# A change to a kernel

A Trainium2 kernel in raw Bass. Each change is traced through the code before it is run; then its result is given, and at the end why.

## The inputs

From the reference program:

~~~python
D_MODEL = 1024
BATCH = 1
SEQ = 1024
DEPTH = 1
CHUNK = 64
NORM_EPS = 1e-6
ROPE_THETA = 500000.0
HEAD_DIM = 64
ATT_HEADS = (D_MODEL // 2) // HEAD_DIM
ATT_KV_HEADS = ATT_HEADS // 4
Q_PER_KV = ATT_HEADS // ATT_KV_HEADS
ATT_ROT_DIM = HEAD_DIM // 4
IDX_HEADS = 8
IDX_DIM = 32
IDX_ROT_DIM = IDX_DIM // 4
TOPK_MAX = 256
Q_BLOCK = 128
ATT_WIDTH = ATT_HEADS * HEAD_DIM
MLSTM_HEAD_DIM = 128
MLSTM_HEADS = (D_MODEL // 2) // MLSTM_HEAD_DIM
MLSTM_WIDTH = MLSTM_HEADS * MLSTM_HEAD_DIM
CONV_WIDTH = 4
MIX_WIDTH = ATT_WIDTH + MLSTM_WIDTH
PROJ_SIZES = (
    ATT_WIDTH,
    ATT_KV_HEADS * HEAD_DIM,
    ATT_KV_HEADS * HEAD_DIM,
    IDX_HEADS * IDX_DIM,
    IDX_DIM,
    IDX_HEADS,
    MLSTM_WIDTH,
    MLSTM_WIDTH,
    MLSTM_WIDTH,
    MLSTM_HEADS,
    MLSTM_HEADS,
    MLSTM_WIDTH,
)
PROJ_WIDTH = sum(PROJ_SIZES)
N_EXPERTS = 32
TOP_K = 4
EXPERT_DIM = D_MODEL
SWIGLU_ALPHA = 1.702
SWIGLU_LIMIT = 7.0
EXPERT_BLOCK = 128
_drawn_inputs = setup_inputs
def setup_inputs(seed: int = 0) -> dict:
    key = jax.random.key(seed)
    ks = jax.random.split(key, 20)
    def nrm(k, shape, scale):
        return jax.random.normal(k, shape, jnp.float32) * scale
    return {
        'x': nrm(ks[0], (BATCH, SEQ, D_MODEL), 1.0),
        'mix_norm_w': 1.0 + nrm(ks[1], (DEPTH, D_MODEL), 0.02),
        'w_in': nrm(ks[2], (DEPTH, D_MODEL, PROJ_WIDTH), D_MODEL ** -0.5),
        'conv_w': nrm(ks[3], (DEPTH, CONV_WIDTH, 2 * MLSTM_WIDTH), CONV_WIDTH ** -0.5),
        'conv_b': nrm(ks[4], (DEPTH, 2 * MLSTM_WIDTH), 0.02),
        'igate_b': nrm(ks[5], (DEPTH, MLSTM_HEADS), 0.1),
        'fgate_b': 3.0 + nrm(ks[6], (DEPTH, MLSTM_HEADS), 0.5),
        'mlstm_norm_w': 1.0 + nrm(ks[7], (DEPTH, MLSTM_WIDTH), 0.02),
        'w_out': nrm(ks[8], (DEPTH, MIX_WIDTH, D_MODEL), MIX_WIDTH ** -0.5),
        'ffn_norm_w': 1.0 + nrm(ks[9], (DEPTH, D_MODEL), 0.02),
        'router_w': nrm(ks[10], (DEPTH, D_MODEL, N_EXPERTS), D_MODEL ** -0.5),
        'router_b': nrm(ks[11], (DEPTH, N_EXPERTS), 0.01),
        'w_gate_up': nrm(ks[12], (DEPTH, N_EXPERTS, D_MODEL, 2 * EXPERT_DIM), D_MODEL ** -0.5),
        'b_gate_up': nrm(ks[13], (DEPTH, N_EXPERTS, 2 * EXPERT_DIM), 0.02),
        'w_down': nrm(ks[14], (DEPTH, N_EXPERTS, EXPERT_DIM, D_MODEL), EXPERT_DIM ** -0.5),
        'b_down': nrm(ks[15], (DEPTH, N_EXPERTS, D_MODEL), 0.02),
        'final_norm_w': 1.0 + nrm(ks[16], (D_MODEL,), 0.02),
    }
def setup_inputs(seed=0):
    import zlib
    import numpy as np
    out = dict(_drawn_inputs(seed))
    spreads = {}
    factors = {'igate_b': 8.0, 'b_gate_up': 5.338, 'b_down': 6.181, 'final_norm_w': 2.856}
    for name, (base, spread) in spreads.items():
        noise = np.random.default_rng([zlib.crc32(name.encode()), seed]).standard_normal(out[name].shape)
        drawn = base * np.exp(spread * noise) if base else spread * noise
        out[name] = jnp.asarray(drawn.astype(out[name].dtype))
    for name, factor in factors.items():
        out[name] = (out[name] * factor).astype(out[name].dtype)
    return out
~~~

## The kernel

This version passes the check below. Parts that the changes do not touch are left out, as marked.

~~~python
from contextlib import ExitStack
import numpy as np
import concourse.bass as bass
from concourse import mybir
F32 = mybir.dt.float32
F32R = mybir.dt.float32r
I32 = mybir.dt.int32
U32 = mybir.dt.uint32
ALU = mybir.AluOpType
ACT = mybir.ActivationFunctionType
AX = mybir.AxisListType
P = 128
T = 1024
D = 1024
NT = T // P
KC = D // P
EPS = 1e-6
CHUNK = 64
HEADS, HD, KVH = 8, 64, 2
IH, ID = 8, 32
TOPK = 256
# ... lines 22 to 28 stand in the diff
C_AQ, C_AK, C_AV, C_IQ, C_IK, C_IW = 0, 512, 640, 768, 1024, 1056
C_MQ, C_MK, C_MV, C_MI, C_MF, C_MO = 1064, 1576, 2088, 2600, 2604, 2608
NEG = -1.0e30
GONE = -3.0e38
LARGE = 16
MAIN, OVER = P, P // 4
GROUPS = P // OVER
NLMAX = E
ROW_S, ROW_L, ROW_X = 0, LARGE, 2 * LARGE
ROW_O = ROW_X + NLMAX + 2
# ... lines 39 to 53 stand in the diff
    parts, at = [], 0
    def put(name, a):
        nonlocal at
        full = np.zeros((P, a.shape[1]), np.float32)
        full[: a.shape[0]] = a
# ... lines 59 to 62 left out
    put("ident", np.eye(P, dtype=np.float32))
# ... lines 64 to 68 left out
    def swap(period, half):
        m = np.zeros((P, P), np.float32)
        for base in range(0, P, period):
            for a in range(half):
                m[base + a + half, base + a] = -1.0
                m[base + a, base + a + half] = 1.0
        return m
    put("swap_q", swap(HD, HD // 8))
    put("swap_i", swap(ID, ID // 8))
# ... lines 78 to 99 left out
def unused_slots():
    spare = T + np.arange(P, dtype=np.float32)[:, None]
    slot = np.tile(np.arange(MAIN, dtype=np.float32), (P, 1))
    tok = np.arange(NT)[None, :] * P + np.arange(P)[:, None] - T
    part = np.arange(P)[:, None]
# ... lines 105 to 113 left out
QUARTERS = 4
# ... lines 115 to 124 left out
class Semaphores:
    def __init__(self, sem):
# ... lines 127 to 137 left out
        self.a_hthi = sem("a_hthi")
        self.v_rcp = sem("v_rcp")
        self.v_xn = sem("v_xn")
        self.v_htlo = sem("v_htlo")
        self.p_ht = sem("p_ht")
        self.a_whi = sem("a_whi")
        self.g_wlo = sem("g_wlo")
        self.p_ft = sem("p_ft")
        self.a_ev = sem("a_ev")
        self.g_zero = sem("g_zero")
# ... lines 148 to 150 left out
        self.v_ra = sem("v_ra")
        self.a_iqhi = sem("a_iqhi")
        self.v_iqlo = sem("v_iqlo")
        self.a_gate = sem("a_gate")
        self.v_gate = sem("v_gate")
        self.g_stack = sem("g_stack")
        self.p_iwt = sem("p_iwt")
        self.a_iwt = sem("a_iwt")
        self.p_is = sem("p_is")
        self.a_relu = sem("a_relu")
        self.v_score = sem("v_score")
# ... lines 162 to 164 left out
        self.v_mcol = sem("v_mcol")
        self.a_mexp = sem("a_mexp")
        self.p_decay = sem("p_decay")
        self.a_decay = sem("a_decay")
        self.p_rq = sem("p_rq")
        self.a_rq = sem("a_rq")
        self.g_rq = sem("g_rq")
        self.p_vt = sem("p_vt")
        self.a_vt = sem("a_vt")
# ... lines 174 to 274 left out
def build(nc, I, out):
    def scratch(name, shape, dt):
        return nc.dram_tensor(name, shape, dt, kind="Internal").ap()
    with ExitStack() as ctx:
# ... lines 279 to 282 left out
        def at(name, offset, shape, dt=F32):
            n = 4 * int(np.prod(shape[1:]))
            assert base + offset + n <= limit, (name, offset, n, limit - base)
            used[name] = (offset, offset + n)
            return nc.alloc_sbuf_tensor_at(name, shape, dt, offset=base + offset)
        def sem(name):
            return ctx.enter_context(nc.semaphore(name))
        KB = 1024
# ... lines 291 to 295 left out
        def const(name, p0=0, p1=None, c0=0, c1=None):
            a, rows, w = CONST[name]
            return cst[p0:rows if p1 is None else p1, a + c0:a + (w if c1 is None else c1)]
        ident = const("ident")
# ... lines 300 to 307 left out
        iwc = column(NT * IH).rearrange("p (t h) -> p t h", t=NT)
# ... lines 309 to 312 left out
        mcol = column(NT * 16).rearrange("p (c k h) -> p c k h", c=NT, k=4)
        mexp = column(NT * 12).rearrange("p (c k h) -> p c k h", c=NT, k=3)
        decay = column(MH * NT).rearrange("p (h c) -> p h c", h=MH)
# ... lines 316 to 318 left out
        Q0 = W0 + 24 * KB
# ... lines 320 to 323 left out
        SCW = sum(P * (i + 1) for i in range(2, NT))
        X0 = S0 + 4 * SCW
        G0 = X0 + 12 * KB
        ht_hi = at("ht_hi", H0, [P, KC, T], F32R)
        ht_lo = at("ht_lo", H0 + 32 * KB, [P, KC, T], F32R)
        w_raw = at("w_raw", W0, [P, 2, KC, P])
        w_hi = at("w_hi", W0 + 8 * KB, [P, 2, KC, P], F32R)
        w_lo = at("w_lo", W0 + 16 * KB, [P, 2, KC, P], F32R)
        qt = at("qt", Q0, [P, 4, T])
        kt = at("kt", Q0 + 16 * KB, [P, T])
        vtok = at("vtok", Q0 + 20 * KB, [P, NT, P])
        xt = at("xt", Q0, [P, 2, D])
        xn = at("xn", Q0 + 8 * KB, [P, 2, D])
        wnb = at("wnb", Q0 + 16 * KB, [P, D])
        mqk = at("mqk", M0, [P, 8, T + 4])
        rbuf = at("rbuf", M0, [P, 2, T])
        mvtok = at("mvtok", V0, [P, NT, MH, MD + 1])
        rope_i = at("rope_i", V0, [P, 2, T])
        rtmp = at("rtmp", V0 + 8 * KB, [P, T])
        score = at("score", S0, [P, SCW])
        iqt = at("iqt", X0, [P, 2, T])
        ikt = at("ikt", X0 + 8 * KB, [P, T])
        iq_hi = at("iq_hi", Q0, [P, 2, IH, P], F32R)
        iq_lo = at("iq_lo", Q0 + 8 * KB, [P, 2, IH, P], F32R)
# ... lines 348 to 360 stand in the diff
        cmul = at("cmul", X0 + 8 * KB, [P, T])
        ctmp = at("ctmp", G0 + 4 * KB, [P, T])
        mixt = at("mixt", H0, [P, KC, T])
        HW = MH * (MD + 1)
# ... lines 365 to 372 left out
        m_in = at("m_in", H0 + 32 * KB, [P, MH, MD + 1])
        m_nd = at("m_nd", H0 + 32 * KB + 2080, [P, MH, MD + 1])
        m_up = at("m_up", H0 + 32 * KB + 4160, [P, MH, MD + 1])
        m_n = at("m_n", H0 + 32 * KB + 6240, [P, MH, MD + 1])
        state = at("state", H0 + 32 * KB + 8320, [P, MH, MD + 1])
# ... lines 378 to 385 left out
        wo_hi = at("wo_hi", Q0, [P, KC, D], F32R)
# ... lines 387 to 474 left out
        ps = ctx.enter_context(nc.psum_tensor("ps", [P, 8, 512], F32))
        def pair(b):
            return ps[:, b:b + 2, :].rearrange("p b n -> p (b n)")
        mo_d = scratch("mo_d", (MH, P, T), F32)
# ... lines 479 to 485 left out
        ld_x, ld_w, st_mo = (s.ld_x0, s.ld_x1), (s.ld_w0, s.ld_w1), (s.st_mo0, s.st_mo1)
# ... lines 487 to 499 left out
        def hot_of(n):
            half = NT * TOP // 2
# ... lines 502 to 505 left out
        def _(sp):
            sp.dma_start(cst[:], I["c_const"]).then_inc(s.ld_const, 16)
            sp.dma_start(wnb[:], I["mix_norm_w"][0:1, :].to_broadcast([P, D])).then_inc(s.ld_wn, 16)
            for t in range(NT):
# ... lines 510 to 512 left out
                if t == 1:
                    for f in range(2):
                        for dst, src, w in fts[f]:
                            sp.dma_start(w_raw[:, f % 2, :, dst:dst + w], w_in[:, :, src:src + w]).then_inc(ld_w[f % 2], 16)
# ... lines 517 to 523 left out
                        sp.dma_start(convw[:, f, k:k + 1], I["conv_w"][0, k, f * P:(f + 1) * P].unsqueeze(1)).then_inc(s.ld_small, 16)
                    sp.dma_start(convb[:, f:f + 1], I["conv_b"][0, f * P:(f + 1) * P].unsqueeze(1)).then_inc(s.ld_small, 16)
                for h in range(MH):
                    sp.dma_start(mnw[:, h:h + 1], I["mlstm_norm_w"][0, h * P:(h + 1) * P].unsqueeze(1)).then_inc(s.ld_small, 16)
            for f in range(2, NFT):
# ... lines 529 to 541 stand in the diff
            for c in range(NT):
                if c >= 2:
                    sp.wait_ge(s.g_mix, c - 1)
                sp.dma_start(m_o[:, c % 2, :, :], mo_d[:, :, c * P:(c + 1) * P].rearrange("h p t -> p h t")).then_inc(
                    (s.ld_mo0, s.ld_mo1)[c % 2], 16)
# ... lines 547 to 554 left out
            for t in range(NT + 1):
# ... lines 556 to 559 left out
                if t >= 1:
                    rows = slice((t - 1) * P, t * P)
                    sp.wait_ge(s.v_x2, t)
                    sp.dma_start(x2_d[rows, :], x2[:, (t - 1) % 2, :]).then_inc(st_x[(t - 1) % 2], 16)
                    sp.wait_ge(s.v_h2, t)
                    sp.dma_start(h2_d[rows, :], h2[:, (t - 1) % 2, :]).then_inc(st_h[(t - 1) % 2], 16)
            sp.dma_start(slots[:], I["c_slots"]).then_inc(s.ld_bias, 16)
            for h in range(2):
                rows = slice(E * h, E * h + E)
                sp.dma_start(braw[rows, 0:2 * D], I["b_gate_up"][0, :, :]).then_inc(s.ld_bias, 16)
                sp.dma_start(braw[rows, 2 * D:3 * D], I["b_down"][0, :, :]).then_inc(s.ld_bias, 16)
# ... lines 571 to 573 left out
            def load(u, m, e):
                sp.wait_ge(s.p_pc, u.nth(PIECES, m + 1))
                slot = m % RING
                if m < 8:
                    c0, k0 = D * (m // 2 % 2) + 512 * (m // 4), 4 * (m % 2)
                    src = gu_w[bass.ds(e, 1), :, k0:k0 + 4, c0:c0 + 512].rearrange("o p c n -> (o p) c n")
                    sp.dma_start(gu_piece(e_raw, slot), src).then_inc(s.ld_g[slot], 16)
                else:
                    k0 = 2 * (m - 8)
                    src = dn_w[bass.ds(e, 1), :, k0:k0 + 2, :].rearrange("o p c n -> (o p) c n")
                    sp.dma_start(dn_piece(e_raw, slot), src).then_inc(s.ld_g[slot], 16)
# ... lines 585 to 623 left out
        landed = [sum(16 * len(fts[g]) for g in range(f % 2, f + 1, 2)) for f in range(NFT)]
        @block.gpsimd
        def _(gp):
            conv = Steps(gp, s.g_conv)
            def convolve(n):
                f, step = n // CONV_STEPS, n % CONV_STEPS
                if step == 0:
                    gp.wait_ge(s.a_ev, FT_MQK + f + 1)
                    if f >= 1:
                        gp.wait_ge(s.a_silu, f)
                    conv(nc.gpsimd.tensor_scalar(ctmp[:], mqk[:, f, 4:4 + T], convw[:, f, 3:4], convb[:, f:f + 1], ALU.mult, ALU.add))
                elif step % 2 == 1:
                    k = step // 2
                    conv(nc.gpsimd.tensor_scalar(cmul[:], mqk[:, f, 1 + k:1 + k + T], convw[:, f, k:k + 1], 1.0, ALU.mult, ALU.mult))
                    conv.done()
# ... lines 639 to 664 stand in the diff
                    gp.wait_ge(s.ld_rope, 32)
                    gp.wait_ge(s.a_rq, j + 1)
                    nc.gpsimd.tensor_tensor(qtmp[:], qtmp[:], rope_q[:, 1, :], ALU.mult).then_inc(s.g_rq, 1)
                    nc.gpsimd.tensor_tensor(ft, ft, rope_q[:, 0, :], ALU.mult).then_inc(s.g_rq, 1)
# ... lines 669 to 678 stand in the diff
            m1(nc.gpsimd.memset(minus1, -1.0))
            m1(nc.gpsimd.memset(mhalf, -0.5))
            gp.wait_ge(s.a_mexp, 1)
            m1(nc.gpsimd.tensor_scalar(mexp[:, :, 1, :], mexp[:, :, 1, :], MD ** -0.5, 1.0, ALU.mult, ALU.mult))
            nc.gpsimd.memset(state[:], 0.0).then_inc(s.g_st, 1)
# ... lines 684 to 689 left out
            def m_quotient(c):
                gp.wait_ge(s.a_abs, c + 1)
                for h in range(MH):
                    m1(nc.gpsimd.tensor_scalar(mden[:, h:h + 1], mabs[:, h:h + 1], mexp[:, c, 2, h:h + 1], 1.0, ALU.max, ALU.mult))
# ... lines 694 to 698 left out
                nc.gpsimd.tensor_tensor(m_h[:], m_n[:, :, 0:MD], mrd.unsqueeze(2).to_broadcast([P, MH, MD]), ALU.mult).then_inc(s.g_h, 1)
            def m_root(c):
                gp.wait_ge(s.a_sq, c + 1)
                m1(nc.gpsimd.tensor_scalar(mrs_, mss, 1.0 / MD, EPS, ALU.mult, ALU.add))
# ... lines 703 to 736 left out
            nc.gpsimd.memset(q_lo[:].bitcast(F32), 0.0).then_inc(s.g_zero, 1)
            for c in range(0, KC, 2):
                gp.wait_ge(s.a_wohi, c + 1)
                nc.gpsimd.tensor_tensor(wo_lo[:, c, :], wo_raw[c][:], wo_hi[:, c, :].bitcast(F32), ALU.subtract).then_inc(s.g_wolo, 1)
# ... lines 741 to 752 left out
            nc.gpsimd.tensor_tensor(earlier[:], const("before"), const("ones"), ALU.subtract).then_inc(s.g_bias, 1)
# ... lines 754 to 824 left out
        def _(act):
            act.wait_ge(s.ld_const, 16)
            def ht_hi_of(t):
                act.wait_ge(s.p_ht, t + 1)
                nc.scalar.activation(ht_hi[:, :, t * P:(t + 1) * P],
                                     pair(2 * (t % 2)).rearrange("p (c n) -> p c n", c=KC), ACT.Copy).then_inc(s.a_hthi, 1)
# ... lines 831 to 840 left out
            def hi(f):
                act.wait_ge(ld_w[f % 2], landed[f])
                if f >= 2:
                    act.wait_ge(s.p_ft, f - 1)
                nc.scalar.activation(w_hi[:, f % 2, :, :], w_raw[:, f % 2, :, :], ACT.Copy).then_inc(s.a_whi, 1)
            def evacuate(f):
                act.wait_ge(s.p_ft, f + 1)
                src = pair(4 + 2 * (f % 2))
                if f < FT_IK:
                    nc.scalar.activation(iqt[:, f, :], src, ACT.Copy).then_inc(s.a_ev, 1)
                elif f == FT_IK:
                    nc.scalar.activation(ikt[:], src, ACT.Copy).then_inc(s.a_ev, 1)
                elif f == FT_SMALL:
                    act.wait_ge(s.ld_gate, 48)
                    nc.scalar.activation(row_i[0:MH, :], src[0:MH, :], ACT.Identity, bias=igb[0:MH, :]).then_inc(s.a_gate, 1)
                    nc.scalar.activation(row_f[0:MH, :], src[32:32 + MH, :], ACT.Identity, bias=fgb[0:MH, :]).then_inc(s.a_gate, 1)
                    nc.scalar.activation(iwt[0:IH, :], src[64:64 + IH, :], ACT.Copy, scale=1.0 / 16.0).then_inc(s.a_ev, 1)
                    act.wait_ge(s.a_gate, 2)
                    nc.scalar.activation(row_t[0:MH, :], row_f[0:MH, :], ACT.Abs).then_inc(s.a_gate, 1)
                    act.wait_ge(s.a_gate, 3)
# ... lines 861 to 886 stand in the diff
            def at_out(i):
# ... lines 888 to 944 stand in the diff
                    act.wait_ge(s.g_m1, 3)
                else:
                    act.wait_ge(s.g_w, c)
                if c >= 2:
                    act.wait_ge(s.p_up, c - 1)
                for h in range(MH):
                    nc.scalar.activation(m_kw[:, c % 2, h, :], ps[:, 0, h * P:(h + 1) * P], ACT.Copy, scale=mexp[:, c, 1, h:h + 1])
                for h in range(MH):
                    nc.scalar.activation(m_ex[:, h, :], ps[:, 2, h * P:(h + 1) * P], ACT.Exp, bias=mcol[:, c, 0, h:h + 1])
                nc.scalar.activation(m_sc[:], ps[:, 1, :].rearrange("p (h n) -> p h n", h=MH), ACT.Copy, scale=MD ** -0.5).then_inc(s.a_s1, 1)
            def m_out(dst, bank, signal):
                for k in range(2):
                    m = nc.scalar.activation(dst[:, 2 * k:2 * k + 2, :], ps[:, bank + k, 0:2 * (MD + 1)].rearrange("p (h n) -> p h n", h=2), ACT.Copy)
                m.then_inc(signal, 1)
            m_chunk(0)
            for c in range(NT + 2):
# ... lines 961 to 965 left out
                if 1 <= c <= NT:
                    act.wait_ge(s.g_n, c)
                    nc.scalar.activation(mabs, m_n[:, :, MD], ACT.Abs).then_inc(s.a_abs, 1)
# ... lines 969 to 1010 left out
            def pt_out(u):
# ... lines 1012 to 1015 left out
                nc.scalar.activation(a_t[:, u % 2, 0:i + 1, :], pair(4)[:, 0:P * (i + 1)].rearrange("p (c n) -> p c n", n=P),
                                     ACT.Copy).then_inc(s.a_pt, 1)
            act.wait_ge(s.g_mix, NT)
            act.wait_ge(s.g_rq, 15)
            nc.scalar.activation(k_hi[:], kt[:], ACT.Copy).then_inc(s.a_qkhi, 1)
            def q_hi_of(i):
                if i == 0:
                    act.wait_ge(s.g_zero, 4)
                if i >= 2:
                    act.wait_ge(s.p_s, HEADS * (i - 1))
                for g in range(KVH):
                    rows = slice(HD * g, HD * g + HD)
                    nc.scalar.activation(q_hi[rows, i % 2, 4 * g:4 * g + 4, :], qt[rows, :, i * P:(i + 1) * P], ACT.Copy).then_inc(s.a_qkhi, 1)
# ... lines 1029 to 1047 left out
            def h2t_out(t):
# ... lines 1049 to 1051 left out
                nc.scalar.activation(h2t[:, t % 2, :, :], pair(4).rearrange("p (c n) -> p c n", c=KC), ACT.Copy).then_inc(s.a_h2t, 1)
            act.wait_ge(s.ld_wo, 16 * KC)
            for c in range(KC):
                nc.scalar.activation(wo_hi[:, c, :], wo_raw[c][:], ACT.Copy).then_inc(s.a_wohi, 1)
            def mx_hi_of(t):
                if t >= 2:
                    act.wait_ge(s.p_out, t - 1)
                nc.scalar.activation(mx_hi[:, t % 2, :, :], mixt[:, :, t * P:(t + 1) * P], ACT.Copy).then_inc(s.a_mxhi, 1)
            def lt_out(t):
# ... lines 1061 to 1063 left out
                nc.scalar.activation(lt[:], ps[:, 6, 0:P], ACT.Copy).then_inc(s.a_lt, 1)
# ... lines 1065 to 1075 left out
            nc.scalar.activation(gates, gates, ACT.Exp).then_inc(s.a_gexp, 1)
            act.wait_ge(s.ld_bias, 80)
            act.wait_ge(s.g_bias, 1)
            nc.scalar.activation(bias[0:E, :], braw[0:E, :], ACT.Copy).then_inc(s.a_bias, 1)
            nc.scalar.activation(bhi[E:2 * E, :], braw[E:2 * E, :], ACT.Copy).then_inc(s.a_bias, 1)
# ... lines 1081 to 1086 left out
            def hi(u, m):
                if m >= PIECES:
                    u, m = Unit(u.loop, u.a, u.b + 1, u.kind), m - PIECES
                act.wait_ge(s.ld_g[m % RING], u.nth(32, 16 * (m // RING + 1)))
                act.wait_ge(s.p_pc, u.nth(PIECES, m + RING - HRING + 1))
                nc.scalar.activation(e_whi[:, m % HRING, :], e_raw[:, m % RING, :], ACT.Copy).then_inc(s.e_hi, 1)
            def x_hi(u):
                act.wait_ge(s.p_xt, u.nth(1, 2))
                nc.scalar.activation(xh[:, XNEXT[u.kind], :, :], pair(XBANK[u.kind]).rearrange("p (k n) -> p k n", k=KC),
                                     ACT.Copy).then_inc(s.e_xh, 1)
            def xo_hi(v):
                act.wait_ge(s.p_xo, v.nth(1, 1))
                nc.scalar.activation(xo[:], ps[:, 7, 0:KC * OVER].rearrange("p (k n) -> p k n", k=KC), ACT.Copy).then_inc(s.e_xoh, 1)
            def sigmoid(u, j):
                act.wait_ge(s.e_act, u.nth(8, 8 + 4 * j + 1))
                nc.scalar.activation(sg[:], gm[:], ACT.Sigmoid, scale=ALPHA).then_inc(s.e_sg, 1)
            def sigmoid_over(v, j):
                act.wait_ge(s.e_over, v.nth(8, 8 + 4 * j + 1))
                nc.scalar.activation(sgo[:], go[:], ACT.Sigmoid, scale=ALPHA).then_inc(s.e_sgo, 1)
            def at_hi(u, j):
                act.wait_ge(s.p_eat, u.nth(2, j + 2))
                nc.scalar.activation(ath[:, 4 * j:4 * j + 4, :], ps[:, 6, :].rearrange("p (k n) -> p k n", k=4), ACT.Copy).then_inc(s.e_ah, 1)
            def at_over(v, j):
                act.wait_ge(s.p_ao, v.nth(2, j + 2))
                nc.scalar.activation(ato[:, 4 * j:4 * j + 4, :], ps[:, 7, P * j:P * j + P].rearrange("p (k n) -> p k n", k=4),
                                     ACT.Copy).then_inc(s.e_aoh, 1)
            def y_out(u, col):
                act.wait_ge(s.p_pc, u.nth(PIECES, PIECES + RING))
                act.wait_ge(s.st_y, u.nth(16, 16))
                nc.scalar.activation(ym[:], pair(4), ACT.Copy, scale=wgate[:, bass.ds(col, 1)]).then_inc(s.e_y, 1)
            def yo_out(u, v, col):
                act.wait_ge(s.p_pc, u.nth(PIECES, PIECES + RING))
                act.wait_ge(s.st_yo, v.nth(16, 16))
                nc.scalar.activation(yo[:], ps[:, 2, 0:D // GROUPS], ACT.Copy, scale=wgo[:, bass.ds(col, 1)]).then_inc(s.e_yo, 1)
# ... lines 1121 to 1125 left out
            first = Unit(0, 2, 0, "L")
# ... lines 1127 to 1129 left out
            nc.scalar.activation(xh[:, 0, :, :], pair(2).rearrange("p (k n) -> p k n", k=KC), ACT.Copy).then_inc(s.e_xh, 1)
# ... lines 1131 to 1156 left out
            def act_small(u, col, v):
# ... lines 1158 to 1176 left out
                hi(u, 13)
                hi(u, 14)
# ... lines 1179 to 1189 left out
        def product(dst, a_hi, a_lo, b_hi, b_lo, first, last):
            nc.tensor.matmul(dst, a_hi, b_hi, start=first, stop=False)
            nc.tensor.matmul(dst, a_hi, b_lo, start=False, stop=False)
            return nc.tensor.matmul(dst, a_lo, b_hi, start=False, stop=last)
        @block.tensor
        def _(pe):
            pe.wait_ge(s.ld_const, 16)
            for t in range(NT):
                pe.wait_ge(s.v_xn, t + 1)
                if t >= 2:
                    pe.wait_ge(s.v_htlo, t - 1)
                    pe.wait_ge(s.a_hthi, t - 1)
# ... lines 1202 to 1220 stand in the diff
                pe.wait_ge(s.a_ev, j + 1)
                if j == 2:
                    pe.wait_ge(s.v_rm, 1)
                for half in range(2):
# ... lines 1225 to 1237 stand in the diff
                if u >= 2:
                    pe.wait_ge(s.a_relu, u - 1)
                if h == 0:
                    pe.wait_ge(s.v_iqlo, 4 * (i - 1) + 1)
                for a in range(0, w, 512):
                    b = min(a + 512, w)
# ... lines 1244 to 1249 stand in the diff
                m = nc.tensor.transpose(pair(2)[:, c * P:(c + 1) * P], stack[:, c * P:(c + 1) * P], ident)
            m.then_inc(s.p_mcol, 1)
            for h in range(MH):
# ... lines 1253 to 1261 stand in the diff
                    if j == 0:
                        pe.wait_ge(s.v_mcol, 1)
                        pe.wait_ge(s.a_decay, 1)
                    if j >= 2:
                        pe.wait_ge(s.a_rq, j - 1)
                    for half in range(2):
# ... lines 1268 to 1282 stand in the diff
            pe.wait_ge(s.a_vt, 5)
            def pair_of_heads(h, bank):
                o_ = (h % 2) * (MD + 1)
                return ps[:, bank + h // 2, o_:o_ + MD + 1]
            def m_chunk(c):
                tok, mt = slice(c * P, (c + 1) * P), slice(4 + c * P, 4 + (c + 1) * P)
                if c >= 1:
                    pe.wait_ge(s.a_s1, c)
                for h in range(MH):
                    nc.tensor.transpose(ps[:, 0, h * P:(h + 1) * P], mqk[:, 4 + h, mt], ident)
                for h in range(MH):
                    nc.tensor.matmul(ps[:, 1, h * P:(h + 1) * P], mqk[:, 4 + h, mt], mqk[:, h, mt], start=True, stop=True)
                for h in range(MH):
                    nc.tensor.matmul(ps[:, 2, h * P:(h + 1) * P], const("pick", c0=h * P, c1=(h + 1) * P), row_t[0:MH, tok],
                                     start=True, stop=False)
                    m = nc.tensor.matmul(ps[:, 2, h * P:(h + 1) * P], ident, const("future"), start=False, stop=True)
                m.then_inc(s.p_s1, 1)
            m_chunk(0)
            for c in range(NT + 2):
                if c < NT:
                    mt = slice(4 + c * P, 4 + (c + 1) * P)
# ... lines 1304 to 1306 left out
                    for h in range(MH):
                        m = nc.tensor.matmul(pair_of_heads(h, 3), m_w[:, h, :], mvtok[:, c, h, :], start=True, stop=True)
# ... lines 1309 to 1473 left out
            def gu_step(u, v, p):
                j, g, half, buf = p // 4, p // 2 % 2, p % 2, 1 if u.kind == "S" else 0
# ... lines 1476 to 1499 left out
            def a_transposes(u, v, j):
# ... lines 1501 to 1504 left out
                if u.kind == "L":
                    pe.wait_ge(s.e_over, v.nth(8, 8 + 4 * j + 4))
                    nc.tensor.transpose(ps[:, 7, P * j:P * j + P], ao[:], ident).then_inc(s.p_ao, 1)
# ... lines 1508 to 1571 left out
        def _(dve):
            dve.wait_ge(s.ld_const, 16)
            dve.wait_ge(s.ld_wn, 16)
            def ht_lo_of(t):
                dve.wait_ge(s.a_hthi, t + 1)
                lo = ht_lo[:, :, t * P:(t + 1) * P]
                nc.vector.tensor_tensor(lo, pair(2 * (t % 2)).rearrange("p (c n) -> p c n", c=KC),
                                        ht_hi[:, :, t * P:(t + 1) * P].bitcast(F32), ALU.subtract).then_inc(s.v_htlo, 1)
# ... lines 1580 to 1589 left out
            for j in range(3):
                ft = iqt[:, j, :] if j < 2 else ikt[:]
                dve.wait_ge(s.p_ri, j + 1)
                if j >= 1:
                    dve.wait_ge(s.v_ra, j)
                nc.vector.tensor_tensor(rtmp[:], pair(2 * (j % 2)), rope_i[:, 1, :], ALU.mult).then_inc(s.v_rm, 1)
# ... lines 1596 to 1598 left out
                nc.vector.tensor_tensor(ft, ft, rtmp[:], ALU.add).then_inc(s.v_ra, 1)
            dve.wait_ge(s.a_iqhi, 1)
            nc.vector.tensor_tensor(ik_lo[:], ikt[:], ik_hi[:].bitcast(F32), ALU.subtract).then_inc(s.v_iqlo, 1)
            def iq_lo_of(i):
                for g in range(4):
                    rows = slice(ID * g, ID * g + ID)
                    dve.wait_ge(s.a_iqhi, 4 * (i - 2) + g + 2)
                    nc.vector.tensor_tensor(iq_lo[rows, i % 2, g::4, :], iqt[rows, :, i * P:(i + 1) * P],
                                            iq_hi[rows, i % 2, g::4, :].bitcast(F32), ALU.subtract).then_inc(s.v_iqlo, 1)
# ... lines 1608 to 1636 left out
            dve.wait_ge(s.a_iwt, 1)
            for i in range(2, NT):
                sc = score[:, score_at[i]:score_at[i] + P * (i + 1)]
                for h in range(IH):
# ... lines 1641 to 1643 left out
                    dve.wait_ge(s.a_relu, u + 1)
                    r = rbuf[:, u % 2, 0:P * (i + 1)]
                    if h == 0:
                        nc.vector.tensor_scalar(sc, r, iwc[:, i, 0:1], None, ALU.mult).then_inc(s.v_score, 1)
                    else:
                        dve.wait_ge(s.v_score, 9 * (i - 2) + h)
                        nc.vector.scalar_tensor_tensor(out=sc, in0=r, scalar=iwc[:, i, h:h + 1], in1=sc,
                                                       op0=ALU.mult, op1=ALU.add).then_inc(s.v_score, 1)
                dve.wait_ge(s.v_score, 9 * (i - 2) + 8)
                nc.vector.tensor_tensor(sc[:, i * P:(i + 1) * P], sc[:, i * P:(i + 1) * P], const("unseen"),
                                        ALU.add).then_inc(s.v_score, 1)
            dve.wait_ge(s.p_mcol, 1)
            nc.vector.tensor_copy(mcol, pair(2).rearrange("p (c k n) -> p c k n", c=NT, k=4)[:, :, :, 0:MH]).then_inc(s.v_mcol, 1)
            dve.wait_ge(s.v_score, 54)
# ... lines 1658 to 1686 left out
            nc.vector.tensor_tensor(k_lo[:], kt[:], k_hi[:].bitcast(F32), ALU.subtract).then_inc(s.v_qklo, 1)
            def q_lo_of(i):
                for g in range(KVH):
                    rows = slice(HD * g, HD * g + HD)
                    dve.wait_ge(s.a_qkhi, 2 * i + g + 2)
                    nc.vector.tensor_tensor(q_lo[rows, i % 2, 4 * g:4 * g + 4, :], qt[rows, :, i * P:(i + 1) * P],
                                            q_hi[rows, i % 2, 4 * g:4 * g + 4, :].bitcast(F32), ALU.subtract).then_inc(s.v_qklo, 1)
            q_lo_of(0)
            for u in range(NT * HEADS):
# ... lines 1696 to 1700 left out
                src, dst = pair(2 * (u % 2))[:, 0:w], a_s[:, u % 2, 0:w]
# ... lines 1702 to 1863 left out
            for q in range(QUARTERS):
# ... lines 1865 to 1869 left out
                half, at_ = (hot_v, hot_w)[2 * q // QUARTERS], n * (q % (QUARTERS // 2))
# ... lines 1871 to 1888 left out
            for b_ in range(GROUPS):
                rows = slice(OVER * b_, OVER * b_ + OVER)
# ... lines 1891 to 1957 left out
            first = Unit(0, 2, 0, "L")
# ... lines 1959 to 2044 left out
~~~

## The check

Each version is built for the chip and then run in the instruction-level simulator with its race detector on. The run must end, and the outputs must be finite and agree with the reference within bounds. A version can fail by a data race, a semaphore race, a deadlock, NaN or inf, wrong values, a read of memory that it has not written, or a refusal by the build. The simulator fills memory that was never written with NaN and refuses most reads of bytes that still belong to an earlier tile. The race detector takes semaphore waits and drains, with what follows from them, as order. Queue order serves between TensorE's matmuls and transposes, except in the row-tile case below; on another engine it does not order a compute instruction's write after an earlier compute instruction's read, whatever the distance. It also counts as data races, when nothing orders them, two engines on one PSUM bank and 32-partition quadrant, reads included; two matmuls from different row tiles of one tiling mode into one bank and quadrant; and two Pool instructions in which different Q7 cores both read or both write the same 16 partitions, the cores being counted from each operand's start partition. A wait on an engine's compute instruction covers its earlier compute instructions. Most reads of SBUF or PSUM bytes last written under another tensor's name are refused, padding included.

## Change 1, to the kernel above

~~~diff
--- before.py
+++ after.py
@@ -22,7 +22,6 @@
 MH, MD = 4, 128
 CONV = 4
 CONV_STEPS = 2 * CONV - 1
-assert 8 * CONV_STEPS == 4 * 14
 E, TOP = 32, 4
 FE = 1024
 ALPHA, LIMIT = 1.702, 7.0
@@ -39,15 +38,17 @@
 NROWS = ROW_O + LARGE + 2
 PIECES, RING, HRING = 12, 6, 4
 CAPT = (T - MAIN) // MAIN
-FT_IQ, FT_IK, FT_SMALL, FT_Q, FT_K, FT_V, FT_MQK, FT_MV, FT_MO, NFT = 0, 2, 3, 4, 8, 9, 10, 18, 22, 26
+FT_IQ, FT_IK, FT_SMALL, FT_MV, FT_MO, FT_MQK, FT_Q, FT_K, FT_V, NFT = 0, 2, 3, 4, 8, 12, 20, 24, 25, 26
+PARTS = 16
+CONV_EACH = 5
 def feature_tiles():
     tiles = [[(0, C_IQ, P)], [(0, C_IQ + P, P)]]
     tiles += [[(ID * r, C_IK, ID) for r in range(4)]]
     tiles += [[(0, C_MI, MH), (32, C_MF, MH), (64, C_IW, IH)]]
+    tiles += [[(0, C_MV + P * j, P)] for j in range(4)] + [[(0, C_MO + P * j, P)] for j in range(4)]
+    tiles += [[(0, C_MQ + P * j, P)] for j in range(4)] + [[(0, C_MK + P * j, P)] for j in range(4)]
     tiles += [[(0, C_AQ + HD * j, HD), (HD, C_AQ + HD * (j + 4), HD)] for j in range(4)]
     tiles += [[(0, C_AK, P)], [(0, C_AV, P)]]
-    tiles += [[(0, C_MQ + P * j, P)] for j in range(4)] + [[(0, C_MK + P * j, P)] for j in range(4)]
-    tiles += [[(0, C_MV + P * j, P)] for j in range(4)] + [[(0, C_MO + P * j, P)] for j in range(4)]
     return tiles
 CONST = {}
 def constants():
@@ -348,13 +349,14 @@
         ik_hi = at("ik_hi", Q0 + 16 * KB, [P, T], F32R)
         ik_lo = at("ik_lo", Q0 + 20 * KB, [P, T], F32R)
         rope_q = at("rope_q", X0, [P, 2, T])
-        qtmp = at("qtmp", X0 + 8 * KB, [P, T])
+        qtmp = at("qtmp", Q0 + 20 * KB, [P, T])
         row_i = at("row_i", M0 + 24 * KB, [P, T])
         row_f = at("row_f", M0 + 28 * KB, [P, T])
         row_t = at("row_t", G0, [P, T])
         row_b = at("row_b", V0 + 12 * KB, [P, T])
         iwt = at("iwt", M0 + 8 * KB, [P, T])
-        vtmp = at("vtmp", X0, [P, 2, T])
+        vtmp = [at("vtmp0", G0 + 4 * KB, [P, T]), at("vtmp1", X0 + 8 * KB, [P, T])]
+        vwide = at("vwide", X0 + 4 * KB, [P, T])
         stack = at("stack", M0 + 12 * KB, [P, T])
         mrow = at("mrow", M0 + 16 * KB, [P, T])
         carry = at("carry", M0 + 20 * KB, [P, T])
@@ -529,13 +531,14 @@
                 sp.wait_ge(s.g_wlo, f - 1)
                 for dst, src, w in fts[f]:
                     sp.dma_start(w_raw[:, f % 2, :, dst:dst + w], w_in[:, :, src:src + w]).then_inc(ld_w[f % 2], 16)
-                if f == 5:
+                if f == FT_MQK + 2:
                     sp.wait_ge(s.a_relu, 48)
                     sp.wait_ge(s.p_is, 48)
                     sp.dma_start(rope_q[:], I["c_rope_q"]).then_inc(s.ld_rope, 16)
-            for j in range(4):
-                sp.wait_ge(s.a_ev, FT_MO + j + 1)
-                sp.dma_start(mo_d[j], vtmp[:, (FT_MO + j) % 2, :]).then_inc(st_mo[j % 2], 16)
+                if FT_MO + 3 <= f < FT_MO + 7:
+                    j = f - FT_MO - 3
+                    sp.wait_ge(s.a_ev, FT_MO + j + 1)
+                    sp.dma_start(mo_d[j], vtmp[j % 2][:]).then_inc(st_mo[j % 2], 16)
             sp.wait_ge(st_mo[0], 32)
             sp.wait_ge(st_mo[1], 32)
             sp.wait_ge(s.p_ft, NFT)
@@ -639,26 +642,28 @@
                 else:
                     conv(nc.gpsimd.tensor_tensor(ctmp[:], ctmp[:], cmul[:], ALU.add))
                     conv.done()
-            for f in range(NFT):
-                gp.wait_ge(s.a_whi, f + 1)
-                if f >= 2:
-                    gp.wait_ge(s.p_ft, f - 1)
-                nc.gpsimd.tensor_tensor(w_lo[:, f % 2, :, :], w_raw[:, f % 2, :, :],
-                                        w_hi[:, f % 2, :, :].bitcast(F32), ALU.subtract).then_inc(s.g_wlo, 1)
+            for f in range(NFT + 1):
+                if f < NFT:
+                    gp.wait_ge(s.a_whi, f + 1)
+                    if f >= 2:
+                        gp.wait_ge(s.p_ft, f - 1)
+                    nc.gpsimd.tensor_tensor(w_lo[:, f % 2, :, :], w_raw[:, f % 2, :, :],
+                                            w_hi[:, f % 2, :, :].bitcast(F32), ALU.subtract).then_inc(s.g_wlo, 1)
                 if f == 0:
                     gp.wait_ge(s.p_ht, NT)
                     nc.gpsimd.memset(iq_hi[:].bitcast(F32), 0.0)
                     nc.gpsimd.memset(iq_lo[:].bitcast(F32), 0.0).then_inc(s.g_zero, 1)
                 if f == 3:
                     nc.gpsimd.memset(stack[:], 0.0).then_inc(s.g_stack, 1)
+                if f == FT_MV + 1:
+                    gp.wait_ge(s.v_gate, 12)
+                    gp.wait_ge(s.v_ra, 3)
+                    nc.gpsimd.memset(mvtok[:, :, :, MD:MD + 1], 1.0).then_inc(s.g_zero, 1)
                 if f == FT_MQK:
                     gp.wait_ge(s.v_score, 6 * 9)
-                    gp.wait_ge(s.v_gate, 12)
                     gp.wait_ge(s.p_iwt, 1)
                     gp.wait_ge(s.p_mcol, 1)
                     nc.gpsimd.memset(mqk[:, :, 0:4], 0.0).then_inc(s.g_zero, 1)
-                    gp.wait_ge(s.v_ra, 3)
-                    nc.gpsimd.memset(mvtok[:, :, :, MD:MD + 1], 1.0).then_inc(s.g_zero, 1)
                 if FT_Q + 2 <= f <= FT_K + 2:
                     j = f - 2 - FT_Q
                     ft = qt[:, j, :] if j < 4 else kt[:]
@@ -669,10 +674,12 @@
                     gp.wait_ge(s.g_rq, 3 * j + 2)
                     nc.gpsimd.tensor_tensor(ft, ft, qtmp[:], ALU.add).then_inc(s.g_rq, 1)
                 if f == FT_MQK + 2:
-                    gp.wait_ge(s.g_rq, 15)
+                    gp.wait_ge(st_mo[0], 32)
+                    gp.wait_ge(st_mo[1], 32)
                     gp.wait_ge(s.ld_small, 16 * (8 * CONV + 8 + MH))
-                if f >= FT_MQK + 2:
-                    for n in range(4 * (f - FT_MQK - 2), 4 * (f - FT_MQK - 1)):
+                if FT_MQK + 2 <= f < NFT:
+                    first = CONV_EACH * (f - FT_MQK - 2)
+                    for n in range(first, min(first + CONV_EACH, 8 * CONV_STEPS)):
                         convolve(n)
             m1 = Steps(gp, s.g_m1)
             gp.wait_ge(s.p_ft, NFT)
@@ -861,26 +868,28 @@
                     nc.scalar.activation(row_t[0:MH, :], row_t[0:MH, :], ACT.Exp, scale=-1.0).then_inc(s.a_gate, 1)
                     act.wait_ge(s.a_gate, 4)
                     nc.scalar.activation(row_t[0:MH, :], row_t[0:MH, :], ACT.Ln, bias=1.0).then_inc(s.a_gate, 1)
-                elif f < FT_K:
+                elif f < FT_MO:
+                    if f >= FT_MV + 2:
+                        act.wait_ge(s.p_vt, f - FT_MV - 1)
+                    elif f == FT_MV + 1:
+                        act.wait_ge(s.v_iqlo, 1)
+                    nc.scalar.activation(vtmp[f % 2][:], src, ACT.Copy).then_inc(s.a_ev, 1)
+                elif f < FT_MQK:
+                    if f < FT_MO + 2:
+                        act.wait_ge(s.p_vt, f - FT_MO + 3)
+                    else:
+                        act.wait_ge(st_mo[f % 2], 16)
+                    nc.scalar.activation(vtmp[f % 2][:], src, ACT.Sigmoid).then_inc(s.a_ev, 1)
+                elif FT_Q <= f < FT_K:
                     nc.scalar.activation(qt[:, f - FT_Q, :], src, ACT.Copy).then_inc(s.a_ev, 1)
                 elif f == FT_K:
                     nc.scalar.activation(kt[:], src, ACT.Copy).then_inc(s.a_ev, 1)
-                elif f == FT_V or FT_MV <= f < FT_MO:
-                    if f == FT_V:
-                        act.wait_ge(s.g_rq, 15)
-                    else:
-                        act.wait_ge(s.p_vt, 1 if f < FT_MV + 2 else f - FT_MV)
-                    nc.scalar.activation(vtmp[:, f % 2, :], src, ACT.Copy).then_inc(s.a_ev, 1)
-                elif f < FT_MV:
-                    if f == FT_MQK:
-                        act.wait_ge(s.g_zero, 2)
+                elif f == FT_V:
+                    act.wait_ge(s.g_rq, 15)
+                    nc.scalar.activation(vwide[:], src, ACT.Copy).then_inc(s.a_ev, 1)
+                else:
+                    act.wait_ge(s.g_zero, 3)
                     nc.scalar.activation(mqk[:, f - FT_MQK, 4:4 + T], src, ACT.Copy).then_inc(s.a_ev, 1)
-                else:
-                    if f < FT_MO + 2:
-                        act.wait_ge(s.p_vt, f - FT_MO + 4)
-                    else:
-                        act.wait_ge(st_mo[f % 2], 16)
-                    nc.scalar.activation(vtmp[:, f % 2, :], src, ACT.Sigmoid).then_inc(s.a_ev, 1)
             def silu(f):
                 act.wait_ge(s.g_conv, 7 * (f + 1))
                 nc.scalar.activation(mqk[:, f, 4:4 + T], ctmp[:], ACT.Silu).then_inc(s.a_silu, 1)
@@ -888,57 +897,76 @@
                 act.wait_ge(s.p_at, i + 1)
                 nc.scalar.activation(mixt[:, 0:4, i * P:(i + 1) * P], ps[:, 7, :].rearrange("p (c n) -> p c n", n=P),
                                      ACT.Copy).then_inc(s.a_at, 1)
-            for f in range(NFT + 2):
-                if f < NFT:
+            def rows_of_values(j):
+                act.wait_ge(s.p_vt, j + 1)
+                if j == 0:
+                    act.wait_ge(s.g_zero, 2)
+                src = pair(4 + 2 * (j % 2)) if j < 4 else pair(2)
+                dst = mvtok[:, :, j, 0:MD] if j < 4 else vtok[:]
+                nc.scalar.activation(dst, src.rearrange("p (t n) -> p t n", t=NT), ACT.Copy).then_inc(s.a_vt, 1)
+            hi(0)
+            for f in range(1, FT_MV):
+                hi(f)
+                evacuate(f - 1)
+            hi(FT_MV)
+            evacuate(FT_SMALL)
+            hi(FT_MV + 1)
+            act.wait_ge(s.v_ra, 3)
+            nc.scalar.activation(ik_hi[:], ikt[:], ACT.Copy).then_inc(s.a_iqhi, 1)
+            def iq_hi_of(i):
+                if i == 2:
+                    act.wait_ge(s.g_zero, 1)
+                if i >= 4:
+                    act.wait_ge(s.p_is, IH * (i - 3))
+                for g in range(4):
+                    rows = slice(ID * g, ID * g + ID)
+                    nc.scalar.activation(iq_hi[rows, i % 2, g::4, :], iqt[rows, :, i * P:(i + 1) * P], ACT.Copy).then_inc(s.a_iqhi, 1)
+            iq_hi_of(2)
+            act.wait_ge(s.p_iwt, 1)
+            nc.scalar.activation(iwc, ps[:, 0, 0:NT * IH].rearrange("p (t h) -> p t h", t=NT), ACT.Copy).then_inc(s.a_iwt, 1)
+            evacuate(FT_MV)
+            hi(FT_MV + 2)
+            evacuate(FT_MV + 1)
+            hi(FT_MV + 3)
+            for u in range(6 * IH):
+                i, h = 2 + u // IH, u % IH
+                w = P * (i + 1)
+                if h == 2 and i + 1 < NT:
+                    iq_hi_of(i + 1)
+                act.wait_ge(s.p_is, u + 1)
+                if u >= 2:
+                    act.wait_ge(s.v_score, 9 * ((u - 2) // IH) + (u - 2) % IH + 1)
+                nc.scalar.activation(rbuf[:, u % 2, 0:w], pair(2 * (u % 2))[:, 0:w], ACT.Relu).then_inc(s.a_relu, 1)
+                if u == 3:
+                    rows_of_values(0)
+                if u == 5:
+                    rows_of_values(1)
+                if u == 42:
+                    evacuate(FT_MV + 2)
+                    hi(FT_MV + 4)
+            act.wait_ge(s.v_mcol, 1)
+            nc.scalar.activation(mexp, mcol[:, :, 1:4, :], ACT.Exp).then_inc(s.a_mexp, 1)
+            act.wait_ge(s.p_decay, 1)
+            nc.scalar.activation(decay, ps[:, 0, 0:MH * NT].rearrange("p (h c) -> p h c", h=MH), ACT.Exp).then_inc(s.a_decay, 1)
+            rows_of_values(2)
+            for f in range(FT_MV + 4, NFT + 2):
+                if FT_MV + 4 < f < NFT:
                     hi(f)
                 for j in range(8):
-                    if FT_MQK + 2 + (CONV_STEPS * j + CONV_STEPS - 1) // 4 == f:
+                    if FT_MQK + 2 + (CONV_STEPS * j + CONV_STEPS - 1) // CONV_EACH == f:
                         silu(j)
                 if FT_Q + 2 <= f <= FT_K + 2:
                     j = f - 2 - FT_Q
                     act.wait_ge(s.p_rq, j + 1)
                     if j >= 1:
                         act.wait_ge(s.g_rq, 3 * j)
-                    else:
-                        act.wait_ge(s.a_relu, 48)
-                        act.wait_ge(s.p_is, 48)
                     nc.scalar.activation(qtmp[:], pair(2 * (j % 2)), ACT.Copy).then_inc(s.a_rq, 1)
-                if 1 <= f <= NFT:
+                if f <= NFT:
                     evacuate(f - 1)
-                if f == FT_SMALL + 1:
-                    act.wait_ge(s.v_ra, 3)
-                    nc.scalar.activation(ik_hi[:], ikt[:], ACT.Copy).then_inc(s.a_iqhi, 1)
-                    def iq_hi_of(i):
-                        if i == 2:
-                            act.wait_ge(s.g_zero, 1)
-                        if i >= 4:
-                            act.wait_ge(s.p_is, IH * (i - 3))
-                        for g in range(4):
-                            rows = slice(ID * g, ID * g + ID)
-                            nc.scalar.activation(iq_hi[rows, i % 2, g::4, :], iqt[rows, :, i * P:(i + 1) * P], ACT.Copy).then_inc(s.a_iqhi, 1)
-                    iq_hi_of(2)
-                    act.wait_ge(s.p_iwt, 1)
-                    nc.scalar.activation(iwc, ps[:, 0, 0:NT * IH].rearrange("p (t h) -> p t h", t=NT), ACT.Copy).then_inc(s.a_iwt, 1)
-                    for u in range(6 * IH):
-                        i, h = 2 + u // IH, u % IH
-                        w = P * (i + 1)
-                        if h == 2 and i + 1 < NT:
-                            iq_hi_of(i + 1)
-                        act.wait_ge(s.p_is, u + 1)
-                        if u >= 2:
-                            act.wait_ge(s.v_score, 9 * ((u - 2) // IH) + (u - 2) % IH + 1)
-                        nc.scalar.activation(rbuf[:, u % 2, 0:w], pair(2 * (u % 2))[:, 0:w], ACT.Relu).then_inc(s.a_relu, 1)
-                    act.wait_ge(s.v_mcol, 1)
-                    nc.scalar.activation(mexp, mcol[:, :, 1:4, :], ACT.Exp).then_inc(s.a_mexp, 1)
-                    act.wait_ge(s.p_decay, 1)
-                    nc.scalar.activation(decay, ps[:, 0, 0:MH * NT].rearrange("p (h c) -> p h c", h=MH), ACT.Exp).then_inc(s.a_decay, 1)
-                if f == FT_V + 2 or FT_MV + 2 <= f <= FT_MO + 1:
-                    j = 0 if f == FT_V + 2 else f - 1 - FT_MV
-                    act.wait_ge(s.p_vt, j + 1)
-                    if j == 1:
-                        act.wait_ge(s.g_zero, 3)
-                    dst = vtok[:] if j == 0 else mvtok[:, :, j - 1, 0:MD]
-                    nc.scalar.activation(dst, pair(2 * ((j + 1) % 2)).rearrange("p (t n) -> p t n", t=NT), ACT.Copy).then_inc(s.a_vt, 1)
+                if f == FT_MO + 1:
+                    rows_of_values(3)
+                if f == FT_V + 2:
+                    rows_of_values(4)
             def m_chunk(c):
                 act.wait_ge(s.p_s1, c + 1)
                 if c == 0:
@@ -1202,19 +1230,31 @@
                 for c in range(KC):
                     m = nc.tensor.transpose(pair(2 * (t % 2))[:, c * P:(c + 1) * P], xn[:, t % 2, c * P:(c + 1) * P], ident)
                 m.then_inc(s.p_ht, 1)
-            def project(f):
-                pe.wait_ge(s.g_wlo, f + 1)
-                if f == 0:
-                    pe.wait_ge(s.v_htlo, NT)
-                    pe.wait_ge(s.a_hthi, NT)
-                if f >= 2:
-                    pe.wait_ge(s.a_ev, f - 1)
-                for half in range(2):
-                    tok = slice(half * 512, half * 512 + 512)
-                    for c in range(KC):
-                        m = product(ps[:, 4 + 2 * (f % 2) + half, :], w_hi[:, f % 2, c, :], w_lo[:, f % 2, c, :],
-                                    ht_hi[:, c, tok], ht_lo[:, c, tok], c == 0, c == KC - 1)
-                m.then_inc(s.p_ft, 1)
+            def project_part(f, n):
+                half, c = n // KC, n % KC
+                if n == 0:
+                    pe.wait_ge(s.g_wlo, f + 1)
+                    if f == 0:
+                        pe.wait_ge(s.v_htlo, NT)
+                        pe.wait_ge(s.a_hthi, NT)
+                    if f >= 2:
+                        pe.wait_ge(s.a_ev, f - 1)
+                    if FT_MV + 2 <= f < FT_MO + 2:
+                        pe.wait_ge(s.a_vt, f - FT_MV - 1)
+                tok = slice(half * 512, half * 512 + 512)
+                m = product(ps[:, 4 + 2 * (f % 2) + half, :], w_hi[:, f % 2, c, :], w_lo[:, f % 2, c, :],
+                            ht_hi[:, c, tok], ht_lo[:, c, tok], c == 0, c == KC - 1)
+                if n == PARTS - 1:
+                    m.then_inc(s.p_ft, 1)
+            def project(f, since=0):
+                for n in range(since, PARTS):
+                    project_part(f, n)
+            def value_transposes(j):
+                f = FT_MV + j
+                pe.wait_ge(s.a_ev, f + 1)
+                for t in range(NT):
+                    m = nc.tensor.transpose(pair(4 + 2 * (j % 2))[:, t * P:(t + 1) * P], vtmp[f % 2][:, t * P:(t + 1) * P], ident)
+                m.then_inc(s.p_vt, 1)
             for f in range(4):
                 project(f)
             for j in range(3):
@@ -1225,13 +1265,16 @@
                     m = nc.tensor.matmul(ps[:, 2 * (j % 2) + half, :], const("swap_i"),
                                          (iqt[:, j, :] if j < 2 else ikt[:])[:, half * 512:half * 512 + 512], start=True, stop=True)
                 m.then_inc(s.p_ri, 1)
+            project(FT_MV)
             pe.wait_ge(s.a_ev, 4)
             pe.wait_ge(s.v_rm, 3)
             for t in range(NT):
                 m = nc.tensor.transpose(ps[:, 0, t * IH:(t + 1) * IH], iwt[0:IH, t * P:(t + 1) * P], ident[0:IH, 0:IH])
             m.then_inc(s.p_iwt, 1)
+            project(FT_MV + 1)
             pe.wait_ge(s.a_iwt, 1)
             pe.wait_ge(s.v_iqlo, 1)
+            part = 0
             for u in range(6 * IH):
                 i, h = 2 + u // IH, u % IH
                 w = P * (i + 1)
@@ -1244,6 +1287,13 @@
                     m = product(pair(2 * (u % 2))[:, a:b], iq_hi[:, i % 2, h, :], iq_lo[:, i % 2, h, :], ik_hi[:, a:b], ik_lo[:, a:b],
                                 True, True)
                 m.then_inc(s.p_is, 1)
+                if u == 1:
+                    value_transposes(0)
+                if u == 3:
+                    value_transposes(1)
+                if u >= 8 and u % 2 == 0:
+                    project_part(FT_MV + 2 + part // PARTS, part % PARTS)
+                    part += 1
             pe.wait_ge(s.v_gate, 12)
             pe.wait_ge(s.a_relu, 48)
             for c in range(NT):
@@ -1253,9 +1303,12 @@
                 m = nc.tensor.matmul(ps[:, 0, h * NT:(h + 1) * NT], const("pick", c0=h * P, c1=(h + 1) * P),
                                      mrow[0:MH, 0:NT], start=True, stop=True)
             m.then_inc(s.p_decay, 1)
-            for f in range(4, NFT + 1):
+            value_transposes(2)
+            for f in range(FT_MV + 3, NFT + 1):
                 if f < NFT:
-                    project(f)
+                    project(f, part - PARTS if f == FT_MV + 3 else 0)
+                if f == FT_MO:
+                    value_transposes(3)
                 if FT_Q + 1 <= f <= FT_K + 1:
                     j = f - 1 - FT_Q
                     pe.wait_ge(s.a_ev, f)
@@ -1268,15 +1321,11 @@
                         m = nc.tensor.matmul(ps[:, 2 * (j % 2) + half, :], const("swap_q"),
                                              (qt[:, j, :] if j < 4 else kt[:])[:, half * 512:half * 512 + 512], start=True, stop=True)
                     m.then_inc(s.p_rq, 1)
-                if f == FT_V + 1 or FT_MV + 1 <= f <= FT_MO:
-                    j = 0 if f == FT_V + 1 else f - FT_MV
+                if f == FT_V + 1:
                     pe.wait_ge(s.a_ev, f)
                     pe.wait_ge(s.a_rq, 5)
-                    if j >= 2:
-                        pe.wait_ge(s.a_vt, j - 1)
                     for t in range(NT):
-                        m = nc.tensor.transpose(pair(2 * ((j + 1) % 2))[:, t * P:(t + 1) * P],
-                                                vtmp[:, (f - 1) % 2, t * P:(t + 1) * P], ident)
+                        m = nc.tensor.transpose(pair(2)[:, t * P:(t + 1) * P], vwide[:, t * P:(t + 1) * P], ident)
                     m.then_inc(s.p_vt, 1)
             pe.wait_ge(s.a_silu, 8)
             pe.wait_ge(s.a_ev, NFT)
~~~

### Trace

1. Hunks in order.
 - The assert on `CONV_STEPS` goes.
 - Feature tiles are reordered: IQ 0, IK 2, SMALL 3, MV 4, MO 8, MQK 12, Q 20, K 24, V 25.
 - `qtmp` moves to Q0+20K. `vtmp` becomes `vtmp0` at G0+4K and `vtmp1` at X0+8K. `vwide` is new at X0+4K.
 - SP: the rope_q load moves to f=14, and the `mo_d` stores to f=11..14.
 - Pool: memsets move, the rope loop runs to f=26, convolution takes 5 steps per f.
 - ACT: `evacuate` is reordered, `rows_of_values` is new, the prologue is unrolled.
 - PE: `project_part`, `value_transposes`, and projections interleaved with the index scores.

2. SBUF addresses. S0..X0 holds score; X0..X0+8K holds iqt, then rope_q; X0+8K..+12K holds ikt, cmul and `vtmp1`. G0 = X0+12K holds row_t; G0+4K holds ctmp and `vtmp0`. `qtmp` at Q0+20K shares bytes with ik_lo and vtok. `vwide` shares bytes with rope_q[:,1,:].

3. Is ikt dead when `vtmp1` is written? `vtmp[f % 2]` gives MV+1 (f=5) → `vtmp1`. Readers of ikt: PE swap (before v_rm), DVE rotation (v_ra 3), ACT ik_hi (a_iqhi 1), DVE ik_lo (v_iqlo 1). `evacuate(5)` waits `v_iqlo` 1. The ik_hi copy is ACT's own read; DVE's ik_lo waits `a_iqhi` 1 and v_iqlo 1 follows, so the wait covers it. DVE's use of ikt in line 1596-1598, if any, is covered by the v_ra chain. Closed.

4. `vtmp0` at G0+4K: f=4. Only ctmp shares it by the printed lines; ctmp is first written at f=14 on Pool. Earlier users of G0+4K are not printed beyond ctmp. Space: ctmp already occupied it.

5. Prologue on ACT: hi(0); hi(1),ev(0); hi(2),ev(1); hi(3),ev(2); hi(4); ev(3); hi(5). hi(4) waits p_ft 3 and the load of f=4, where SP waits g_wlo 3. Pool at f=3 sets the stack memset. hi(5) waits p_ft 4. PE does project 0..3, so p_ft=4 is reached. project(2) waits a_ev 1, project(3) waits a_ev 2. Good. ik_hi waits v_ra 3. PE swaps wait a_ev j+1 up to 3. Good. project(4) waits g_wlo 5 and a_ev 3. iwt transposes wait a_ev 4 and v_rm 3. project(5) waits g_wlo 6 and a_ev 4. Pool at f=5 needs a_whi 6, p_ft 4, then after its subtract waits `v_gate` 12 and v_ra 3, then memsets mvtok.

6. Does v_gate 12 depend on anything later? The gate chain on DVE stands in omitted lines 1608 to 1636, before the score loop; it needs a_gate 5, from ev(3), and g_stack, from Pool at f=3. So Pool proceeds to f=6.

7. ACT next: iq_hi_of(2), iwc, ev(4) waits p_ft 5, hi(6) waits p_ft 5 and its load. SP f=6 waits g_wlo 5. ev(5) waits p_ft 6, hi(7) waits p_ft 6 and the load (g_wlo 6). Pool f=6 needs a_whi 7, f=7 needs a_whi 8 and p_ft 6. Both are available. SP for f=8 waits g_wlo 7, for f=9 g_wlo 8. No cycle.

8. PE score loop: u=0,1; then `value_transposes(0)` waits a_ev 5. The a_ev count: f=0,1,2 give 3, small gives 4, ev(4) gives 5. It writes pair(4), banks 4,5. The last reader of banks 4,5 is ev(4), covered. `value_transposes(1)` waits a_ev 6, banks 6,7, after u=3. PE u=2 waits a_relu 1, u=3 waits a_relu 2. ACT u=3: relu waits p_is 4, then `rows_of_values(0)` waits p_vt 1. Then g_zero 2: order of increments on Pool is iq memset (1), mvtok memset at f=5 (2), mqk memset at f=12 (3). p_vt 1 is issued before u=2. ACT u=5 waits p_vt 2, issued after u=3. Good.

9. From u=8, every even u issues one part: u=8..46 gives 20 parts. Part 0..15 is f=6, parts 16..19 are f=7 n=0..3. f=6 n=0 (u=8) waits g_wlo 7, a_ev 5, a_vt 1. f=6 completes at u=38 → p_ft 7. f=7 n=0 at u=40 waits g_wlo 8, a_ev 6, a_vt 2. ACT at u=42: ev(6) waits p_ft 7 and p_vt 1, writes vtmp0; then hi(8) waits p_ft 7. PE reaches p_ft 7 at u=38. SP load of f=8 waits g_wlo 7. Good.
 a_vt increments: rows(0)=1, rows(1)=2, rows(2)=3, rows(3)=4, rows(4)=5, and later `pe.wait_ge(s.a_vt, 5)` agrees.

10. Can the interleaved partial group harm PSUM accumulation? f=6 parts use banks 4,5 and scores use banks 0..3; the Trainium skill's PSUM page says a first matmul clears only its own bank's bits. `project_part` on banks 6 at u=40 follows a_vt 2. Closed.

11. After the loop: PE stacks transposes into pair(2) after v_gate 12 and a_relu 48, then decay into bank 0, then `value_transposes(2)`: a_ev 7 (from ev(6)), writes pair(4), read by ev(6) already. ACT: mexp, decay, `rows_of_values(2)` p_vt 3. Then PE f=7 from n = part − PARTS = 4. It continues, p_ft 8.

12. ACT loop from f=8: hi(8) is skipped as done; ev(7) waits p_ft 8 and p_vt 2, writes vtmp1. f=9: hi(9) waits p_ft 8; ev(8): MO, f<10, waits p_vt 8−8+3=3, writes vtmp0 whose reader was value_transposes(2). Then `rows_of_values(3)` waits p_vt 4. PE f=8: project(8) waits g_wlo 9, a_ev 7, and a_vt 3; then value_transposes(3) waits a_ev 8, writes banks 6,7 (read by ev(7)), reads vtmp1. Project(9) waits a_vt 4, a_ev 8. ACT ev(8) needs p_ft 9 (project 8), then rows(3) gives a_vt 4, then project(9). hi(9) precedes ev(8), independent. No cycle. ev(9) waits p_vt 4. ev(10) waits st_mo[0] 16; ev(11) waits st_mo[1] 16.

13. SP stores: after the load of f=11, j=0 waits a_ev 9; f=12, a_ev 10; f=13, a_ev 11; f=14, a_ev 12. Store 0 needs load 11 issued: g_wlo 10, which needs hi(9), p_ft 8. Fine. ACT ev(10) at iteration 11: hi(11) needs load 11, before store 0, then ev(10) needs store 0. Iteration 12: hi(12) needs load 12, which waits g_wlo 11 (a_whi 11, p_ft 9). ev(11) needs store 1, after load 12. Good. Load 13 waits g_wlo 12, a_whi 12. Store 2 waits a_ev 11. At f=14, rope_q is issued before store 3, with a_relu 48 satisfied. `st_mo` parity: j%2 matches f%2.

14. Pool at f=12: waits v_score 54, p_iwt, p_mcol; memsets mqk. Does MQK ev(12) overwrite rbuf/iwt/stack/mrow/row_i? It waits g_zero 3. decay needs mrow; PE's decay matmul reads mrow at M0+16K. mqk spans it. Does the Pool memset at f=12 follow the decay matmul? `p_ft` 11 at Pool's f=12 was issued after p_decay on PE, and a wait covers earlier ones. DVE's carry and row reads end by v_gate 12. Closed.

15. Convolution: f=14..25, 5 each, 60≥56. n=0 needs a_ev 13 at f=14: ev(12) runs in ACT iteration 13. Conv j finishes at f = 14+(7j+6)//5: 15,16,18,19,20,22,23,25. Step for channel tile k at n=7k: f=14+7k//5, k=7 n=49 f=23 needs a_ev 20. ACT silu(j) occurs in iteration f before ev(f−1). Pool f=15 n=7 waits a_silu 1: conv 7 steps finished at n=6 in the same f; ACT iteration 15: hi(15), silu(0). Pool n=7 needs a_ev 14: ev(13), iteration 14. k=1 at f=15, k=2 n=14 f=16 a_ev 15 (iteration 15), fine.

16. ctmp overwrites vtmp0 and cmul vtmp1: Pool waits both st_mo 32 at f=14. The last store is issued by SP at f=14 after load 14, needing a_ev 12. ACT iteration 12 does ev(11). Load 14 needs g_wlo 13. Pool's subtract 14 needs a_whi 15, hence load 14. No cycle: rope load is independent. PE's transposes of both are before the stores by p_vt.

17. Rope on Pool: f=22..26. ACT f=22: hi(22), silu(5), then p_rq 1, qtmp copy. PE f=21 does project(21), then a_ev 21 (ev(20), ACT iteration 21), swap. Pool f=22 waits a_rq 1, after its subtract which needs a_whi 23. ACT silu(5) at 22 needs g_conv 42: n=41. Pool's f=22 convolution covers n=40..44, placed after the rope step. Rope step j=0 waits a_rq 1, but ACT gives a_rq only after silu(5), which waits g_conv 42.

18. Is that a cycle? In ACT's loop the order is hi(22), `silu(j)`, then `act.wait_ge(s.p_rq, 1)` and the qtmp copy with `a_rq`. For f=22 the test is 14+(7j+6)//5 == 22 → j=5: 41//5=8. Yes. `silu(5)` waits g_conv ≥ 42. Pool before f=22's convolution has run n=0..39, so g_conv = 40. Pool at f=22: subtract, then `gp.wait_ge(s.a_rq, j + 1)` with j=0, then convolutions. Pool waits for a_rq 1, ACT for g_conv 42. The only earlier a_rq increments are none. ACT queue order is in-order, so neither proceeds. In the old file, rope f=6..10 came before convolution from f=12, so the two never shared an iteration.

19. The remaining places briefly: `vwide` shares rope_q[:,1,:] and waits g_rq 15; `qtmp` over ik_lo follows p_is 48 through p_rq. Neither is reached.

20. Forecast: the run stops with Pool at `a_rq` ≥ 1 and ACT at `g_conv` ≥ 42, on every schedule. No race was found earlier, so a deadlock is the expected first failure.

Verdict before the run: it deadlocks (chance of passing: 4 in 100).

### Result

The version deadlocked.

~~~text
DeadlockException: Deadlock detected!
simulate(): machine quiescent with 30 timeline(s) still parked — deadlock:
  core 0 I-1080: parked on SemWait { wait: SyncWait { sync_type: semaphore, id: 143, ant_name: Some("a_rq"), wait_mode: sem_ge_imm, wait_value: Some(1), wait_reg: None }, receive_overhead_ns: 35 }
  core 0 I-2039: parked on SemWait { wait: SyncWait { sync_type: semaphore, id: 150, ant_name: Some("g_conv"), wait_mode: sem_ge_imm, wait_value: Some(42), wait_reg: None }, receive_overhead_ns: 8 }
  core 0 I-341: parked on SemWait { wait: SyncWait { sync_type: semaphore, id: 117, ant_name: Some("g_wlo"), wait_mode: sem_ge_imm, wait_value: Some(24), wait_reg: None }, receive_overhead_ns: 0 }
[cut]
~~~

## Trying a fix

Steps 17 and 18 found this fault: I-1080 is Pool's rope wait on `a_rq` 1 and I-2039 is `silu(5)` waiting for `g_conv` 42. I-341's `g_wlo` 24 is SP's load of f=25, stopped behind Pool; the rest is cut.

~~~diff
--- before.py
+++ after.py
@@ -953,7 +953,4 @@
                 if FT_MV + 4 < f < NFT:
                     hi(f)
-                for j in range(8):
-                    if FT_MQK + 2 + (CONV_STEPS * j + CONV_STEPS - 1) // CONV_EACH == f:
-                        silu(j)
                 if FT_Q + 2 <= f <= FT_K + 2:
                     j = f - 2 - FT_Q
@@ -962,4 +959,7 @@
                         act.wait_ge(s.g_rq, 3 * j)
                     nc.scalar.activation(qtmp[:], pair(2 * (j % 2)), ACT.Copy).then_inc(s.a_rq, 1)
+                for j in range(8):
+                    if FT_MQK + 2 + (CONV_STEPS * j + CONV_STEPS - 1) // CONV_EACH == f:
+                        silu(j)
                 if f <= NFT:
                     evacuate(f - 1)
~~~

ACT now copies `qtmp` before `silu`, in Pool's own order of rope, then convolution. At f=22, 23 and 25 the copy needs only `g_rq` 0, 3 and 9 from earlier Pool iterations and `p_rq` 1, 2 and 4, whose `a_ev` counts 21, 22 and 24 come from earlier ACT iterations. No count or address changes. The remaining risk is a race behind the deadlock, above all a left-out tensor that reuses the bytes of `vwide` or `vtmp`. Chance of passing: 77 in 100.

The patched version passed the check.

The pass confirms that the run ends and that no race or wrong value lay behind the deadlock; the patched version was not run on a chip. The patch cures the fault by reordering ACT's own queue, with no wait added. `silu(5)`, `silu(6)` and `silu(7)` now stand behind the `qtmp` copies of their trips. Pool's own order already puts `g_conv` 42, 49 and 56 behind its `a_rq` waits of those trips, so none of the three could have run before its copy. The forecast's doubt about reused bytes rested on left-out lines.

## Why change 1 failed

The deciding rule comes from the code: two waits must not each stand, on its own queue, in front of the increment that the other needs. At f=22 each engine's wait stood in front of the other's increment.

In the kernel before the change the rope trips were f=6..10 and convolution began at f=12, so the two never shared a trip.

A chip would hang too: the Trainium skill's page on debugging hangs names an unsatisfiable set of semaphore waits as a cause, though no chip run shows it.

The trace in hindsight. The forecast before the run was right, by the real cause. Steps 17 and 18 decided it, and they hold. Steps 4 and 6 leaned on left-out lines: the earlier users of the bytes at G0+4K, and the DVE gate chain up to `v_gate` 12. The failing run got past the Pool wait on `v_gate` 12, and the patched version passed with both places unchanged, which settles them for the simulator.

To carry over. When loops are reordered, above all when two pipelines come to share a trip, list on each engine every wait and the increments behind it, and count whether each wait's value can be reached by work that does not itself need that wait to pass.
